# A change to a kernel

A Trainium2 kernel in Tile for eight cores. Each change is traced through the code before it is run; then its result is given, and at the end why.

## The inputs

From the reference program:

~~~python
D_MODEL = 2048
BATCH = 1
SEQ = 256
DEPTH = 1
HEAD_DIM = 128
A_Q_HEADS = 8
A_KV_HEADS = 2
A_REP = A_Q_HEADS // A_KV_HEADS
WINDOW = 128
BLOCK = 128
B_HEADS = 4
D_FF = 5632
ROPE_THETA = 10000.0
EPS = 1e-6
NEG_INF = -1e30
A_Q = A_Q_HEADS * HEAD_DIM
A_KV = A_KV_HEADS * HEAD_DIM
A_WIDTH = A_Q
B_QK = B_HEADS * 2 * HEAD_DIM
B_V = B_HEADS * 2 * HEAD_DIM
B_WIDTH = B_V
GATE_W = 2 * D_MODEL
W_IN_COLS = A_Q + 2 * A_KV + 2 * B_QK + B_V + GATE_W
SPLITS = tuple(np.cumsum([A_Q, A_KV, A_KV, B_QK, B_QK, B_V, D_MODEL])[:].tolist())
kernel_name = "hybrid_gated_window_gqa_diff_attn_macaron"
_drawn_inputs = setup_float32
def setup_float32(seed: int = 0) -> dict:
    key = jax.random.key(0)
    ks = jax.random.split(key, 24)
    L = DEPTH
    def nrm(k, shape, fan_in):
        return jax.random.normal(k, shape, jnp.float32) * (fan_in ** -0.5)
    def gain(k, dim):
        return 1.0 + 0.05 * jax.random.normal(k, (L, dim), jnp.float32)
    return {
        "x": jax.random.normal(ks[0], (BATCH, SEQ, D_MODEL), jnp.float32),
        "ffn1_pre_g": gain(ks[1], D_MODEL),
        "ffn1_w_gate": nrm(ks[2], (L, D_MODEL, D_FF), D_MODEL),
        "ffn1_w_up": nrm(ks[3], (L, D_MODEL, D_FF), D_MODEL),
        "ffn1_w_down": nrm(ks[4], (L, D_FF, D_MODEL), D_FF),
        "ffn1_post_g": gain(ks[5], D_MODEL),
        "mix_pre_g": gain(ks[6], D_MODEL),
        "w_in": nrm(ks[7], (L, D_MODEL, W_IN_COLS), D_MODEL),
        "gate_bias": 0.01 * jax.random.normal(ks[8], (L, GATE_W), jnp.float32),
        "sink_logit": 0.5 * jax.random.normal(ks[9], (L, A_Q_HEADS), jnp.float32),
        "lambda_q1": 0.1 * jax.random.normal(ks[10], (L, HEAD_DIM), jnp.float32),
        "lambda_k1": 0.1 * jax.random.normal(ks[11], (L, HEAD_DIM), jnp.float32),
        "lambda_q2": 0.1 * jax.random.normal(ks[12], (L, HEAD_DIM), jnp.float32),
        "lambda_k2": 0.1 * jax.random.normal(ks[13], (L, HEAD_DIM), jnp.float32),
        "subln_g": gain(ks[14], 2 * HEAD_DIM),
        "w_proj_a": nrm(ks[15], (L, A_WIDTH, D_MODEL), A_WIDTH),
        "w_proj_b": nrm(ks[16], (L, B_WIDTH, D_MODEL), B_WIDTH),
        "w_out": nrm(ks[17], (L, D_MODEL, D_MODEL), D_MODEL),
        "mix_post_g": gain(ks[18], D_MODEL),
        "ffn2_pre_g": gain(ks[19], D_MODEL),
        "ffn2_w_gate": nrm(ks[20], (L, D_MODEL, D_FF), D_MODEL),
        "ffn2_w_up": nrm(ks[21], (L, D_MODEL, D_FF), D_MODEL),
        "ffn2_w_down": nrm(ks[22], (L, D_FF, D_MODEL), D_FF),
        "ffn2_post_g": gain(ks[23], D_MODEL),
    }
def setup_float32(seed=0):
    import zlib
    import numpy as np
    out = dict(_drawn_inputs(seed))
    spreads = {}
    factors = {'gate_bias': 8.0, 'sink_logit': 8.0, 'ffn2_post_g': 3.646}
    for name, (base, spread) in spreads.items():
        noise = np.random.default_rng([zlib.crc32(name.encode()), seed]).standard_normal(out[name].shape)
        drawn = base * np.exp(spread * noise) if base else spread * noise
        out[name] = __import__('jax').numpy.asarray(drawn.astype(out[name].dtype))
    for name, factor in factors.items():
        out[name] = (out[name] * factor).astype(out[name].dtype)
    return out
def setup_inputs():
    return {k: jnp.asarray(v).astype(jnp.bfloat16) for k, v in setup_float32(0).items()}
~~~

## The kernel

This version passes the check below. Parts that the changes do not touch are left out, as marked.

~~~python
import math
import ml_dtypes
import numpy as np
from concourse import bass, mybir
BF = mybir.dt.bfloat16
F32 = mybir.dt.float32
I32 = mybir.dt.int32
ACTF = mybir.ActivationFunctionType
OP = mybir.AluOpType
AX = mybir.AxisListType
GROUPS = [list(range(8))]
D = 2048
EPS = 1e-6
SCALE = 128.0**-0.5
LAM_INIT = 0.8 - 0.6 * math.exp(0.0)
def input_shard_spec():
    ax = ("core_a", "core_b", "hbm")
    spec = {}
    for n in ("ffn1", "ffn2"):
        spec[n + "_w_gate"] = (None, None, ax)
        spec[n + "_w_up"] = (None, None, ax)
        spec[n + "_w_down"] = (None, ax, None)
    spec["w_proj_a"] = (None, None, ax)
    spec["w_proj_b"] = (None, None, ax)
    spec["w_out"] = (None, ax, None)
    spec["sink_logit"] = (None, ax)
    return spec
def _bf16_table():
    t = np.zeros((128, 128 + 16 + 512 + 384), np.float32)
    t[:, 0:128] = np.eye(128)
    t[:, 128:144] = (np.arange(128)[:, None] % 16) == np.arange(16)[None, :]
    i = np.arange(128)
    q, k = i[:, None], i[None, :]
    m = np.zeros((128, 2, 256), np.float32)
    m[:, 0, 128:256] = np.where(k <= q, 0.0, -1e30)
    m[:, 1, 0:128] = np.where(k >= q, 0.0, -1e30)
    t[:, 144:656] = m.reshape(128, 512)
    t[:, 656:1040] = _rope_table()
    return t.astype(ml_dtypes.bfloat16)
def _rope_table():
    pos = np.arange(256, dtype=np.float32)
    inv = (10000.0 ** (-np.arange(0, 128, 2, dtype=np.float32) / 128)).astype(np.float32)
    ang = pos[:, None] * inv[None, :]
    cs = np.stack([np.cos(ang), -np.sin(ang), np.sin(ang)], 1)
    return cs.reshape(2, 128, 3, 64).transpose(1, 0, 2, 3).reshape(128, 384)
def kernel(tc, ins, outs):
    nc = tc.nc
    out = outs[0]
    bft = nc.inline_tensor(_bf16_table(), name="bft")
    f32t = nc.inline_tensor(np.eye(128, dtype=np.float32), name="f32t")
    def after(one, other, sync=False):
        cls = mybir.DependencyClass.Sync if sync else mybir.DependencyClass.NoSync
        tc.add_manual_dep(
            one.ins, other.ins.name, mybir.DependencyInfo(cls, mybir.DependencyReason.DATA), reason="order"
        )
        return one
    with (
        tc.sbuf_pool(name="w", bufs=1) as wp,
        tc.sbuf_pool(name="act", bufs=1) as ap,
        tc.sbuf_pool(name="rot", bufs=2) as rp,
        tc.sbuf_pool(name="one", bufs=1) as rq,
        tc.psum_pool(name="big", bufs=6) as pb,
        tc.psum_pool(name="small", bufs=2) as psm,
        tc.manual_schedule(engines={mybir.EngineType.PE, mybir.EngineType.Activation, mybir.EngineType.DVE, mybir.EngineType.Pool}),
    ):
        def big(shape=(128, 512), dt=F32):
            return pb.tile(list(shape), dt, tag="big", name="big")
        def small(shape, dt=F32):
            return psm.tile(list(shape), dt, tag="small", name="small")
        xs = wp.tile([128, 2, D], BF, tag="xwo", name="xs")
        wg1, wu1, w2 = {}, {}, {}
        def up_loads(n):
            def view(w):
                return ins[n + w][0].rearrange("(kb p) c -> p kb c", p=128)
            vg, vu = view("_w_gate"), view("_w_up")
            todo = []
            for j in range(4):
                ks = slice(4 * j, 4 * j + 4)
                wg1[j] = wp.tile([128, 4, 384], BF, tag=f"wg1_{j}", name=f"wg1_{j}")
                wu1[j] = wp.tile([128, 4, 384], BF, tag=f"wu1_{j}", name=f"wu1_{j}")
                if n == "ffn1" and j == 0:
                    for i in range(2):
                        cs = slice(i * 256, (i + 1) * 256)
                        todo.append((xs[:, :, cs], ins["x"][0, :, cs].rearrange("(x p) c -> p x c", p=128)))
                        for t, v in ((wg1, vg), (wu1, vu)):
                            todo.append((t[j][:, 2 * i : 2 * i + 2, :], v[:, 2 * i : 2 * i + 2, 0:384]))
                    continue
                if n == "ffn1":
                    todo.append(
                        (
                            xs[:, :, j * 512 : (j + 1) * 512],
                            ins["x"][0, :, j * 512 : (j + 1) * 512].rearrange("(x p) c -> p x c", p=128),
                        )
                    )
                todo.append((wg1[j][:], vg[:, ks, 0:384]))
                todo.append((wu1[j][:], vu[:, ks, 0:384]))
            for j in range(4):
                ks = slice(4 * j, 4 * j + 4)
                w2[j] = wp.tile([128, 4, 704], BF, tag=f"w2_{j}", name=f"w2_{j}")
                todo.append((w2[j][:, :, 0:320], vg[:, ks, 384:704]))
                todo.append((w2[j][:, :, 384:704], vu[:, ks, 384:704]))
            return todo
        def up_tail(j):
            nc.gpsimd.tensor_copy(out=w2[j][:, :, 320:384], in_=w2[j][:, :, 640:704])
        wd = {}
        def down_loads(n):
            todo = []
            for j in range(3):
                wd[j] = wp.tile([128, 2, D], BF, tag=f"wd{j}", name=f"wd{j}")
                for i in range(2):
                    k = 2 * j + i
                    np_ = 64 if k == 5 else 128
                    todo.append((wd[j][0:np_, i, :], ins[n + "_w_down"][0, k * 128 : k * 128 + np_, :]))
            return todo
        def load(todo, n=None, trig=None):
            for dst, src in todo[:n]:
                d = nc.sync.dma_start(out=dst, in_=src)
                if trig is not None:
                    after(d, trig, sync=True)
            if n is not None:
                del todo[:n]
        ones = ap.tile([128, 128], BF, name="ones")
        nc.vector.memset(ones[:], 1.0)
        bfc = ap.tile([128, 144], BF, name="bfc")
        nc.sync.dma_start(out=bfc[:], in_=bft[:, 0:144])
        ident = bfc[:, 0:128]
        sel = bfc[:, 128:144]
        rows1 = ap.tile([16, 128], BF, name="rows1")
        nc.scalar.dma_start(out=rows1[:], in_=ins["ffn1_pre_g"][0].rearrange("(a p) -> a p", p=128))
        up1 = up_loads("ffn1")
        load(up1, 15)
        identf_t = ap.tile([128, 128], F32, name="identf")
        nc.sync.dma_start(out=identf_t[:], in_=f32t[:, :])
        identf = identf_t[:]
        load(up1)
        spid = nc.sync.partition_id()
        xo = ap.tile([128, D], BF, tag="fsb1", name="xo")[0:32, :]
        for X in range(2):
            nc.sync.dma_start(
                out=xo[X * 16 : (X + 1) * 16, :], in_=ins["x"][0, bass.ds(spid * 16 + X * 128, 16), :]
            )
        rows = ap.tile([106, 128], BF, name="rows")
        vecs = ["ffn1_pre_g", "ffn1_post_g", "mix_pre_g", "mix_post_g", "ffn2_pre_g", "ffn2_post_g"]
        for i, v in enumerate(vecs):
            nc.gpsimd.dma_start(
                out=rows[i * 16 : (i + 1) * 16, :], in_=ins[v][0].rearrange("(a p) -> a p", p=128)
            )
        gb = ins["gate_bias"]
        for g in range(2):
            nc.sync.dma_start(
                out=rows[96 + 2 * g : 98 + 2 * g, :],
                in_=gb[0, bass.ds(spid * 256 + g * D, 256)].rearrange("(a p) -> a p", p=128),
            )
        nc.gpsimd.dma_start(out=rows[100:102, :], in_=ins["subln_g"][0].rearrange("(a p) -> a p", p=128))
        for i, v in enumerate(["lambda_q1", "lambda_q2", "lambda_k1", "lambda_k2"]):
            nc.gpsimd.dma_start(out=rows[102 + i : 103 + i, :], in_=ins[v][0:1, :])
        sink = ap.tile([128, 1], BF, name="sink")
        nc.gpsimd.dma_start(out=sink[:], in_=ins["sink_logit"][0:1, 0:1].to_broadcast([128, 1]))
        mrt = ap.tile([128, 896], BF, name="mrt")
        mask = mrt[:, 0:512].rearrange("p (a b) -> p a b", a=2)
        rope = mrt[:, 512:896].rearrange("p (x c d) -> p x c d", x=2, c=3)
        load(down_loads("ffn1"))
        nc.sync.dma_start(out=mrt[:], in_=bft[:, 144:1040])
        wi = ins["w_in"]
        def wcols(start, n, k0=0, k1=16):
            return wi[0, k0 * 128 : k1 * 128, bass.ds(start, n)].rearrange("(kb p) c -> p kb c", p=128)
        wqa = wp.tile([128, 16, 192], BF, name="wqa")
        wkb = wp.tile([128, 16, 512], BF, name="wkb")
        qkv_loads = [(wqa[:, k : k + 8, :], wcols(spid * 192, 192, k, k + 8)) for k in (0, 8)]
        for k in range(0, 16, 4):
            for g in range(2):
                qkv_loads.append(
                    (
                        wkb[:, k : k + 4, g * 256 : (g + 1) * 256],
                        wcols((spid // 2) * 256 + 2560 + 1024 * g, 256, k, k + 4),
                    )
                )
        load(qkv_loads, 4)
        nc.gpsimd.memset(wd[2][64:128, 1, :], 0.0)
        for j in range(4):
            up_tail(j)
        onesf = ap.tile([128, 128], F32, name="onesf")
        nc.vector.memset(onesf[:], 1.0)
        epst = ap.tile([128, 1], F32, name="epst")
        nc.vector.memset(epst[:], EPS)
        lnli = ap.tile([128, 1], F32, name="lnli")
        nc.vector.memset(lnli[:], math.log(1.0 - LAM_INIT))
        def act_tables(name):
            nc.scalar.preload_act_table_set(name)
        LN, TANH = "natural_log_exp_and_others", "exp_and_others"
        def rsqrt(dst, src, n, scale, parts=128):
            v = rp.tile([128, 16], F32, tag="nr_v", name="nr_v")[0:parts, 0:n]
            nc.scalar.activation(out=v, in_=src, func=ACTF.Ln, scale=scale, bias=epst[0:parts, :])
            return nc.scalar.activation(out=dst, in_=v, func=ACTF.Exp, scale=-0.5)
        gcol = ap.tile([128, 106], F32, name="gcol")
        def gain(i):
            return gcol[:, i * 16 : (i + 1) * 16].unsqueeze(2).to_broadcast([128, 16, 16])
        act_tables(LN)
        def warm_up(n):
            warm = big()
            for i in range(n):
                nc.tensor.matmul(
                    warm[:], lhsT=ones[:], rhs=ones[:].unsqueeze(1).to_broadcast([128, 4, 128]), start=True, stop=True
                )
        warm_up(5)
        xT = wp.tile([128, 16, 256], BF, tag="xTwq", name="xT")
        sst = ap.tile([128, 2, 4], F32, name="sst")
        r0 = ap.tile([128, 2], F32, name="r0")
        rb = ap.tile([128, 256], F32, tag="rb", name="rb")
        g1col = ap.tile([128, 16], F32, name="g1col")
# ... lines 211 to 226 left out
        def x_squares(j):
            for X in range(2):
                jk = rq.tile([128, 512], BF, tag="junk", name="junk")
                nc.scalar.activation(
                    out=jk[:],
                    in_=xs[:, X, j * 512 : (j + 1) * 512],
                    func=ACTF.Square,
                    accum_out=sst[:, X, j : j + 1],
                )
        def x_stats():
            ssum = ap.tile([128, 2], F32, name="ssum")
            nc.vector.tensor_reduce(out=ssum[:], in_=sst[:], axis=AX.X, op=OP.add)
            rsqrt(r0[:], ssum[:], 2, 1.0 / D)
            act_tables(TANH)
        def x_bcast():
            rbp = small([128, 256])
            for X in range(2):
                rx = rp.tile([128, 128], F32, tag="fg", name="rx")
                nc.vector.tensor_scalar(
                    out=rx[:], in0=onesf[:], scalar1=r0[:, X : X + 1], scalar2=None, op0=OP.mult
                )
                nc.tensor.matmul(
                    rbp[:, X * 128 : (X + 1) * 128], lhsT=rx[:], rhs=identf, start=(X == 0), stop=(X == 1),
                    skip_group_check=True,
                )
            nc.vector.tensor_copy(out=rb[:], in_=rbp[:])
        hT = [ap.tile([128, 256], BF, name=f"hT{i}") for i in range(6)]
        nc.gpsimd.memset(hT[5][64:128, :], 0.0)
        def up_blocks(grp):
            if grp == 0:
                return [(i, g, i) for i in range(3) for g in range(2)]
            return [(0, 0, 3), (0, 1, 3), (1, 0, 4), (1, 1, 4), (2, 0, 5)]
        def up_weight(grp, bank, g, kb):
            j, kk = kb // 4, kb % 4
            if grp == 0:
                return (wu1 if g else wg1)[j][:, kk, bank * 128 : (bank + 1) * 128]
            if bank == 2:
                return w2[j][:, kk, 256:384]
            return w2[j][:, kk, g * 384 + bank * 128 : g * 384 + (bank + 1) * 128]
        def silu(bank_ps, i, c0, n, rbs):
            p0, p1 = (0, 1) if i < 5 else (0, 0)
            np_ = 128 if i < 5 else 64
            us = slice(0, 128) if i < 5 else slice(64, 128)
            gs = slice(0, np_)
            gate, upv = bank_ps[gs, p0, :], bank_ps[us, p1, :]
            if rbs is not None:
                zg = rp.tile([128, 256], BF, tag="zg", name="zg")
                zu = rp.tile([128, 256], BF, tag="zu", name="zu")
# ... lines 275 to 277 left out
            elif i == 5:
                zu = rp.tile([128, 256], BF, tag="zu", name="zu")
                nc.scalar.activation(out=zu[gs, 0:n], in_=upv, func=ACTF.Copy)
                upv = zu[gs, 0:n]
            th = rp.tile([128, 256], BF, tag="th", name="th")
            nc.scalar.activation(out=th[gs, 0:n], in_=gate, func=ACTF.Tanh, scale=0.5)
            ww = rp.tile([128, 256], BF, tag="ww", name="ww")
# ... lines 285 to 301 left out
        def shared(tag, shape):
            return ap.tile(list(shape), BF, tag=tag, name=tag)
        def rows_chunk(ps, lhs_of, rhs_of, n, ks, first, last):
            for k in ks:
                nc.tensor.matmul(ps[:], lhsT=lhs_of(k), rhs=rhs_of(k, n), start=(k == first), stop=(k == last))
        def evac(dst, ps, eng):
            if eng == "a":
                return nc.scalar.activation(out=dst, in_=ps, func=ACTF.Copy)
            return nc.vector.tensor_copy(out=dst, in_=ps)
        def col(f, n):
            return f[:, n * 512 : (n + 1) * 512]
        def down_ops(X):
            return (
                lambda k: hT[k][:, X * 128 : (X + 1) * 128],
                lambda k, n: wd[k // 2][:, k % 2, n * 512 : (n + 1) * 512],
            )
        def a2a(cc, recv, fsb, sem, piece, width=1024):
            cs = slice(piece * width, (piece + 1) * width)
            inc = cc.remote_dma_broadcast_einops(
                recv[:, cs], fsb[:, cs], remote_sem=sem, rearrange="R (S t) f -> S (R t) f"
            )
            trig = cc.last_trigger
            cc.wait_inc(sem, inc, acquire=[recv[:, cs]])
            return trig
        def ag(cc, dst, src, sem, pat="R p f -> S p R f"):
            inc = cc.remote_dma_broadcast_einops(dst, src, remote_sem=sem, repeat=pat)
            trig = cc.last_trigger
            cc.wait_inc(sem, inc, acquire=[dst])
            return trig
        def over_kb(r):
            return r.unsqueeze(1).to_broadcast([128, 16, 16])
        s0 = [ap.tile([128, 16], F32, name=f"s0_{X}") for X in range(2)]
        xg = [ap.tile([128, 16, 16], F32, name=f"xg{X}") for X in range(2)]
        gpp = ap.tile([128, 16], F32, name="gpp")
        def res_prepare(g_post, g_pre):
            nc.gpsimd.tensor_tensor(
                out=gpp[:], in0=gcol[:, g_post * 16 : g_post * 16 + 16],
                in1=gcol[:, g_pre * 16 : g_pre * 16 + 16], op=OP.mult,
            )
            sqs = []
            for X in range(2):
                sq = rp.tile([128, 16, 16], BF, tag="sq0", name="sq0")
                nc.gpsimd.tensor_tensor(out=sq[:], in0=xres[X][:], in1=xres[X][:], op=OP.mult)
                nc.gpsimd.tensor_tensor(out=xg[X][:], in0=xres[X][:], in1=gain(g_pre), op=OP.mult)
                sqs.append(sq)
            return sqs
        def res_stats(sqs):
            for X in range(2):
                ms = small([128, 16])
                for kb in range(16):
                    nc.tensor.matmul(
                        ms[:], lhsT=ones[:], rhs=sqs[X][:, kb, :], start=(kb == 0), stop=(kb == 15)
                    )
                nc.vector.tensor_copy(out=s0[X][:], in_=ms[:])
        class Residual:
            def __init__(self, X, recv, g_post, alpha, coef, pre):
                self.X, self.recv, self.g, self.alpha, self.c, self.pre = X, recv, g_post, alpha, coef * alpha, pre
                self.nq = 3 if pre else 1
            def reduce(self):
                X = self.X
                self.part(0, 16)
            def part(self, k0, k1):
                ks = slice(k0, k1)
                if k0 == 0:
                    self.sq = rq.tile([128, 16, 3, 16], BF, tag="sq", name="sq")
                    self.fg = rp.tile([128, 16, 16], F32, tag="fg", name="fg")
                    if self.pre:
                        self.fgg = ap.tile([128, 16, 16], F32, tag="rb", name="fgg")
# ... lines 370 to 377 left out
                def over_t(g):
                    return g.unsqueeze(2).to_broadcast([128, n, 16])
# ... lines 380 to 391 left out
            def reduce_in(self, parts):
                ms = big((128, 16))
                for k0, k1 in parts:
                    self.part(k0, k1)
                    for kb in range(k0, k1):
                        nc.tensor.matmul(
                            ms[:], lhsT=ones[:], rhs=self.sq[:, kb, 0, :], start=(kb == 0), stop=(kb == 15)
                        )
                r = self.r = rp.tile([128, 16], F32, tag="r", name="r")
                rsqrt(r[:], ms[:], 16, self.alpha * self.alpha / D)
            def stats(self, k0=0, k1=16):
                if k0 == 0:
                    self.ms = big((128, 16))
                for kb in range(k0, k1):
                    nc.tensor.matmul(
                        self.ms[:], lhsT=ones[:], rhs=self.sq[:, kb, 0, :], start=(kb == 0), stop=(kb == 15)
                    )
                if k1 == 16:
                    r = self.r = rp.tile([128, 16], F32, tag="r", name="r")
                    rsqrt(r[:], self.ms[:], 16, self.alpha * self.alpha / D)
            def stats2(self, k0=0, k1=16):
                if k0 == 0:
                    self.ms2 = big((128, 2, 16))
                for kb in range(k0, k1):
                    nc.tensor.matmul(
                        self.ms2[:], lhsT=ones[:], rhs=self.sq[:, kb, 1:3, :], start=(kb == 0), stop=(kb == 15)
                    )
            def hsend(self):
                return ap.tile([128, 256], BF, tag=f"hsend{self.X}", name=f"hsend{self.X}")
            def stream(self, h=None):
                fgg = self.fgg
                nc.vector.scalar_tensor_tensor(
                    out=fgg[:], in0=fgg[:], scalar=self.c, in1=over_kb(self.r[:]), op0=OP.mult, op1=OP.mult
                )
                dst = fgg[:] if h is None else h[:].rearrange("p (k t) -> p k t", k=16)
                self.last = nc.vector.tensor_tensor(out=dst, in0=fgg[:], in1=xg[self.X][:], op=OP.add)
            def scale2(self):
                X, c, r, ms = self.X, self.c, self.r, self.ms2
                u, v, w = (rp.tile([128, 16], F32, tag=t, name=t) for t in "uvw")
# ... lines 431 to 439 left out
                r2 = rp.tile([128, 16], F32, tag="r2", name="r2")
                self.e2 = rsqrt(r2[:], w[:], 16, 1.0 / D)
                return r2
            def normed(self):
                r2, h = self.scale2(), self.hsend()
                self.stream()
                self.last = nc.vector.tensor_tensor(
                    out=h[:].rearrange("p (k t) -> p k t", k=16), in0=self.fgg[:], in1=over_kb(r2[:]), op=OP.mult
                )
                return h
            def update(self, eng=None):
                X, fg, eng = self.X, self.fg, eng or nc.vector
                rc = rp.tile([128, 16], F32, tag="rc", name="rc")
                eng.tensor_scalar(out=rc[:], in0=self.r[:], scalar1=self.c, scalar2=None, op0=OP.mult)
                eng.tensor_tensor(out=fg[:], in0=fg[:], in1=over_kb(rc[:]), op=OP.mult)
                eng.tensor_tensor(out=xres[X][:], in0=xres[X][:], in1=fg[:], op=OP.add)
        banks = [big((128, 2, 256)) for _ in range(3)]
        def xrhs(kb):
            return xT[:, kb, :]
# ... lines 459 to 475 left out
        xres = [ap.tile([128, 16, 16], F32, name=f"xres{X}") for X in range(2)]
# ... lines 477 to 482 left out
        for X in range(2):
            nc.scalar.activation(out=xres[X][:], in_=xop[:, :, X * 16 : (X + 1) * 16], func=ACTF.Copy)
        lp = ap.tile([128, 8], F32, name="lp")
        nc.vector.tensor_tensor(out=lp[:, 0:2], in0=gcol[:, 102:104], in1=gcol[:, 104:106], op=OP.mult)
        hb = ap.tile([128, 4], F32, name="hb")
# ... lines 488 to 502 left out
        nsink = ap.tile([128, 1], F32, name="nsink")
        nc.vector.tensor_scalar(out=nsink[:], in0=sink[:], scalar1=-1.0, scalar2=None, op0=OP.mult)
        act_tables(LN)
        wqb = wp.tile([128, 16, 256], BF, tag="xTwq", name="wqb")
# ... lines 507 to 509 left out
        wgt = wp.tile([128, 16, 512], BF, name="wgt")
# ... lines 511 to 515 left out
        wpa = wp.tile([128, 8, 256], BF, name="wpa")
        wpb = wp.tile([128, 8, 256], BF, name="wpb")
        wo = wp.tile([128, 2, D], BF, tag="xwo", name="wo")
# ... lines 519 to 524 left out
        fsb = [ap.tile([128, D], BF, tag=f"fsb{X}", name=f"fsb{X}") for X in range(2)]
# ... lines 526 to 530 left out
        with tc.collective(
            replica_groups=GROUPS,
            shared_outs=[t[:] for t in (*recv, hall, *kva, oaa, oba)],
            sems=10,
        ) as cc:
# ... lines 536 to 550 left out
            R = [Residual(X, recv[X], 1, 0.5, 0.5, True) for X in range(2)]
            for n in range(4):
# ... lines 553 to 564 left out
                elif n == 2:
                    rows_chunk(ps, lo, ro, n, range(0, 6), 0, 5)
                    h = R[0].normed()
                    evac(col(fsb[1], n), ps[:], "a")
                    ag(cc, hall[:, 0:8, :], h[:], s[4])
                elif n == 0:
                    rows_chunk(ps, lo, ro, n, range(0, 4), 0, 5)
# ... lines 572 to 582 left out
            hc = wp.tile([128, 16, 256], BF, tag="wd0", name="hc")
            scr = wp.tile([128, 4096], BF, tag="wd1", name="scr")
            scr2 = wp.tile([128, 4096], BF, tag="wd2", name="scr2")
            def relayout(X):
                dst, src = hc[:, :, X * 128 : (X + 1) * 128], hall[:, X * 8 : (X + 1) * 8, :]
                for j in range(4):
                    nc.vector.tensor_copy(
                        out=dst[:, 4 * j : 4 * j + 4, :].rearrange("p k (r t) -> p k r t", r=8),
                        in_=src[:, :, 64 * j : 64 * j + 64].rearrange("p r (k t) -> p k r t", k=4),
                    )
            def do_rope(dst, src, H, tab):
                t1 = rq.tile([128, 256], BF, tag="rp1", name="rp1")[:, 0 : H * 128]
                t2 = rq.tile([128, 256], BF, tag="rp2", name="rp2")[:, 0 : H * 128]
                t1 = t1.rearrange("p (h c d) -> p h c d", h=H, c=2)
                t2 = t2.rearrange("p (h c d) -> p h c d", h=H, c=2)
                def t(c):
                    return tab[:, c, :].unsqueeze(1).to_broadcast([128, H, 64])
                nc.vector.tensor_tensor(
                    out=t1, in0=src, in1=t(0).unsqueeze(2).to_broadcast([128, H, 2, 64]), op=OP.mult
                )
                nc.vector.tensor_tensor(out=t2[:, :, 0, :], in0=src[:, :, 1, :], in1=t(1), op=OP.mult)
                nc.vector.tensor_tensor(out=t2[:, :, 1, :], in0=src[:, :, 0, :], in1=t(2), op=OP.mult)
                nc.vector.tensor_tensor(out=dst, in0=t1, in1=t2, op=OP.add)
            def hcd(a, H):
                return a.rearrange("p (h c d) -> p h c d", h=H, c=2)
            vpid = nc.vector.partition_id()
            allT = ap.tile([128, 2, 4, 128], BF, tag="allT", name="allT")
            va = ap.tile([128, 2, 128], BF, name="va")
            vb = scr[:, 0:512].rearrange("p (x c) -> p x c", x=2)
            pay = [ap.tile([128, 192], BF, name=f"pay{X}") for X in range(2)]
            def qkv_a(X):
                hx = slice(X * 128, (X + 1) * 128)
                pa = big((128, 192))
                for kb in range(16):
                    nc.tensor.matmul(
                        pa[:], lhsT=hc[:, kb, hx], rhs=wqa[:, kb, :], start=(kb == 0), stop=(kb == 15)
                    )
                e = nc.scalar.activation(out=pay[X][:], in_=pa[:], func=ACTF.Copy)
                ag(cc, kva[X][:, 0:1536].rearrange("p (r c) -> p r c", r=8), pay[X][:], s[6 + X])
                return e
            def kv_b(X, pk, g, kbs):
                hx = slice(X * 128, (X + 1) * 128)
                for kb in kbs:
                    nc.tensor.matmul(
                        pk[:], lhsT=hc[:, kb, hx], rhs=wkb[:, kb, g * 256 : (g + 1) * 256],
                        start=(kb == 0), stop=(kb == 15),
                    )
            def v_b_out(X, pk):
                nc.scalar.activation(out=vb[:, X], in_=pk[:], func=ACTF.Copy)
            def kb_rope(X, pk):
                rot = rp.tile([128, 256], BF, tag="rot", name="rot")
                do_rope(hcd(rot[:], 2), hcd(pk[:], 2), 2, rope[:, X])
                return rot
            def kb_transpose(X, rot):
                tk = small([128, 256], BF)
                for i in range(2):
                    nc.tensor.transpose(
                        tk[:, i * 128 : (i + 1) * 128], rot[:, i * 128 : (i + 1) * 128], ident
                    )
                nc.scalar.activation(
                    out=allT[:, X, 2:4].rearrange("p a b -> p (a b)"), in_=tk[:], func=ACTF.Copy
                )
            tg = scr[:, 1024:2048].rearrange("p (a b) -> p a b", a=4)
            gbank = {}
            def gate_mm(X, cs):
                if X not in gbank:
                    gbank[X] = big((128, 4, 128))
                for c in cs:
                    for kb in range(16):
                        nc.tensor.matmul(
                            gbank[X][:, c, :], lhsT=wgt[:, kb, c * 128 : (c + 1) * 128],
                            rhs=hc[:, kb, X * 128 : (X + 1) * 128],
                            start=(c == 0 and kb == 0), stop=(c == 3 and kb == 15), skip_group_check=True,
                        )
            def gate_tanh(X):
                for c in range(4):
                    nc.scalar.activation(
                        out=tg[:, c, X * 128 : (X + 1) * 128], in_=gbank[X][:, c, :],
                        func=ACTF.Tanh, scale=0.5, bias=hb[:, c : c + 1],
                    )
            def kva_rope(X):
                raw = rp.tile([128, 256], BF, tag="raw", name="raw")
                nc.vector.tensor_copy(out=raw[:, 0:128], in_=kva[X][:, bass.ds(vpid * 128, 128)])
                nc.vector.tensor_copy(
                    out=raw[:, 128:256], in_=kva[X][:, bass.ds((vpid // 4) * 128 + 1024, 128)]
                )
                nc.vector.tensor_copy(out=va[:, X], in_=kva[X][:, bass.ds((vpid // 4) * 128 + 1280, 128)])
                rota = rp.tile([128, 256], BF, tag="rota", name="rota")
                do_rope(hcd(rota[:], 2), hcd(raw[:], 2), 2, rope[:, X])
                return rota
            def kva_transpose(X, rota):
                tk = small([128, 256], BF)
                for i in range(2):
                    nc.tensor.transpose(
                        tk[:, i * 128 : (i + 1) * 128], rota[:, i * 128 : (i + 1) * 128], ident
                    )
                nc.scalar.activation(
                    out=allT[:, X, 0:2].rearrange("p a b -> p (a b)"), in_=tk[:], func=ACTF.Copy
                )
# ... lines 682 to 692 left out
            h = R[1].normed()
            ag(cc, hall[:, 8:16, :], h[:], s[5])
            load(wqb_loads, 2, R[1].last)
            load(wgt_loads, 2, R[1].last)
            R[1].update(nc.gpsimd)
            sqs = res_prepare(3, 4)
            kv_b(0, pk, 0, range(9, 16))
# ... lines 700 to 712 left out
            hq = ap.tile([128, 16, 128], BF, tag="fsb0", name="hq")
            nc.vector.tensor_copy(out=hq[:], in_=hc[:, :, bass.ds((vpid % 2) * 128, 128)])
            rown = ap.tile([128, 3, 64], BF, name="rown")
# ... lines 716 to 724 left out
            qraw = rq.tile([128, 256], BF, tag="qraw", name="qraw")
            nc.scalar.activation(out=qraw[:], in_=qps[:], func=ACTF.Copy)
            qb = rq.tile([128, 256], BF, tag="qk", name="qk")
# ... lines 728 to 734 left out
            qbT = ap.tile([128, 256], BF, name="qbT")
# ... lines 736 to 759 left out
            sm = ap.tile([128, 16], F32, name="sm")
# ... lines 761 to 767 left out
            sb = ap.tile([128, 16], F32, name="sb")
# ... lines 769 to 774 left out
                nc.scalar.activation(
                    out=pA[:, q, :], in_=sA[:, q, :], func=ACTF.Exp, scale=SCALE, bias=sm[:, 2 + q : 3 + q],
                    accum_out=sm[:, 4 + q : 5 + q],
                )
            nc.scalar.activation(out=sm[:, 6:8], in_=sm[:, 8:10], func=ACTF.Exp)
            eB = scr2[:, 1024:1536].rearrange("p (a b) -> p a b", a=2)
            for m in range(2):
                nc.scalar.activation(
                    out=eB[:, m, :], in_=sB[:, m, :], func=ACTF.Exp, scale=SCALE, bias=sb[:, 2 + m : 3 + m],
                    accum_out=sb[:, 4 + m : 5 + m],
                )
            v_b_out(1, pv)
            nc.vector.tensor_tensor(out=sm[:, 8:10], in0=sm[:, 4:6], in1=sm[:, 6:8], op=OP.add)
            nc.vector.reciprocal(out=sm[:, 10:12], in_=sm[:, 8:10])
            dg = scr2[:, 1536:2048].rearrange("p (a b) -> p a b", a=4)
            for q in range(2):
                nc.vector.tensor_scalar(
                    out=dg[:, q, :], in0=ident, scalar1=sm[:, 10 + q : 11 + q], scalar2=None, op0=OP.mult
                )
            nc.vector.reciprocal(out=sb[:, 6:8], in_=sb[:, 4:6])
            nc.vector.tensor_scalar(out=dg[:, 2, :], in0=ident, scalar1=sb[:, 6:7], scalar2=None, op0=OP.mult)
            nc.vector.tensor_scalar(
                out=dg[:, 3, :], in0=ident, scalar1=sb[:, 7:8], scalar2=lp[:, 5:6], op0=OP.mult, op1=OP.mult
            )
            gate_mm(0, (2, 3))
            tA = small([128, 2, 256])
            for k in range(2):
                for q in range(2):
                    nc.tensor.matmul(
                        tA[:, k, q * 128 : (q + 1) * 128], lhsT=pA[:, q, k * 128 : (k + 1) * 128],
                        rhs=dg[:, q, :], start=(k == 0 and q == 0), stop=(k == 1 and q == 1),
                        skip_group_check=True,
                    )
            pAT = scr2[:, 512:1024].rearrange("p (a b) -> p a b", a=2)
            nc.scalar.activation(out=pAT, in_=tA[:], func=ACTF.Copy)
            gate_mm(1, (0,))
            tB = small([128, 2, 128])
            for k in range(2):
                for m in range(2):
                    nc.tensor.matmul(
                        tB[:, k, :], lhsT=eB[:, m, k * 128 : (k + 1) * 128], rhs=dg[:, 2 + m, :],
                        start=(k == 0 and m == 0), stop=(k == 1 and m == 1), skip_group_check=True,
                    )
            pBT = scr2[:, 2304:2560].rearrange("p (a b) -> p a b", a=2)
            nc.vector.tensor_copy(out=pBT, in_=tB[:])
            oA = big((128, 256))
            for k in range(2):
                nc.tensor.matmul(
                    oA[:], lhsT=va[:, k], rhs=pAT[:, k, :],
                    start=(k == 0), stop=(k == 1),
                )
            oAs = ap.tile([128, 256], BF, tag="ys0", name="oAs")
            tr = nc.vector.tensor_copy(out=oAs[:], in_=oA[:])
            ag(cc, oaa[:], oAs[:], s[8])
            load(up2, 1, tr)
            gate_mm(1, (1,))
            oB = big((128, 2, 128))
            for m in range(2):
                for k in range(2):
                    nc.tensor.matmul(
                        oB[:, m, :], lhsT=vb[:, k, m * 128 : (m + 1) * 128], rhs=pBT[:, k, :],
                        start=(m == 0 and k == 0), stop=(m == 1 and k == 1), skip_group_check=True,
                    )
            gate_mm(1, (2,))
            jb = scr2[:, 2560:2816].rearrange("p (a b) -> p a b", a=2)
            nc.scalar.activation(out=jb, in_=oB[:], func=ACTF.Square)
            ob2 = small([128, 128])
            for m in range(2):
                nc.tensor.matmul(ob2[:], lhsT=ones[:], rhs=jb[:, m, :], start=(m == 0), stop=(m == 1))
            obl = scr2[:, 2816:3072].bitcast(F32)
            obr = scr2[:, 3072:3328].bitcast(F32)
            nc.scalar.activation(out=obl, in_=ob2[:], func=ACTF.Ln, scale=1.0 / 256, bias=epst[:])
            nc.scalar.activation(out=obr, in_=obl, func=ACTF.Exp, scale=-0.5, bias=lnli[:])
            act_tables(TANH)
            oBs = ap.tile([128, 256], BF, tag="ys1", name="oBs")
            for m in range(2):
                tr = nc.vector.scalar_tensor_tensor(
                    out=oBs[:, m * 128 : (m + 1) * 128], in0=oB[:, m, :], scalar=gcol[:, 100 + m : 101 + m],
                    in1=obr, op0=OP.mult, op1=OP.mult,
                )
            ag(cc, oba[:], oBs[:], s[9])
            load(up2, 3, tr)
            gate_tanh(0)
            gate_mm(1, (3,))
            gate_tanh(1)
            act_tables(LN)
            uA = scr[:, 3072:3584].rearrange("p (a b) -> p a b", a=2)
            uB = scr[:, 3584:4096].rearrange("p (a b) -> p a b", a=2)
            mT = ap.tile([128, 2, 256], BF, tag="allT", name="mT")
            obv = oba[:].rearrange("p (h x) (m t) -> p h x m t", x=2, m=2)
            def proj_a(X):
                ts_ = slice(X * 128, (X + 1) * 128)
                pA_ps = big((128, 2, 128))
                for c in range(2):
                    for k in range(8):
                        nc.tensor.matmul(
                            pA_ps[:, c, :], lhsT=wpa[:, k, c * 128 : (c + 1) * 128], rhs=oaa[:, k, ts_],
                            start=(c == 0 and k == 0), stop=(c == 1 and k == 7), skip_group_check=True,
                        )
                nc.vector.scalar_tensor_tensor(
                    out=uA[:, :, ts_], in0=tg[:, 0:2, ts_], scalar=1.0, in1=pA_ps[:], op0=OP.add, op1=OP.mult
                )
            def proj(X, cs=(0, 1)):
                ts_ = slice(X * 128, (X + 1) * 128)
                for c in cs:
                    pB_ps = big((128, 128))
                    for hm in range(8):
                        nc.tensor.matmul(
                            pB_ps[:], lhsT=wpb[:, hm, c * 128 : (c + 1) * 128],
                            rhs=obv[:, hm // 2, X, hm % 2, :], start=(hm == 0), stop=(hm == 7),
                        )
                    nc.vector.scalar_tensor_tensor(
                        out=uB[:, c, ts_], in0=tg[:, 2 + c, ts_], scalar=1.0, in1=pB_ps[:], op0=OP.add, op1=OP.mult
                    )
                    nc.vector.tensor_tensor(
                        out=mT[:, c, ts_], in0=uA[:, c, ts_], in1=uB[:, c, ts_], op=OP.add
                    )
            proj_a(0)
            proj_a(1)
            res_stats(sqs)
            proj(0)
            proj(1, (0,))
        fsb = [ap.tile([128, D], BF, tag=f"fsb{X}", name=f"fsb{X}") for X in range(2)]
        recv = [shared(f"sh_r{X}", [128, D]) for X in range(2)]
        hall2 = shared("sh_h", [128, 16, 256])
        rbx = shared("ys1", [128, 256])
        with tc.collective(
            replica_groups=GROUPS,
            shared_outs=[recv[0][:], recv[1][:], hall2[:], rbx[:]],
            sems=7,
        ) as cc:
            s = cc.sems
            def wout(X, n):
                ps = big()
                rows_chunk(
                    ps, lambda k: mT[:, k, X * 128 : (X + 1) * 128],
                    lambda k, n: wo[:, k, n * 512 : (n + 1) * 512], n, range(2), 0, 1,
                )
                e = evac(col(fsb[X], n), ps[:], "a")
                if n % 2:
                    a2a(cc, recv[X], fsb[X], s[2 * X + n // 2], n // 2)
                return e
            R = [Residual(X, recv[X], 3, 0.5, 1.0, True) for X in range(2)]
            down2 = down_loads("ffn2")
            for n in range(4):
                e = wout(0, n)
            proj(1, (1,))
            load(up2, 3, e)
            warm_up(2)
            R[0].part(0, 8)
            warm_up(1)
            R[0].stats(0, 8)
            R[0].part(8, 16)
            R[0].stats2(0, 8)
            R[0].stats(8, 16)
            wout(1, 0)
            R[0].stats2(8, 16)
            h = R[0].hsend()
            R[0].stream(h)
            ag(cc, hall2[:, 0:8, :], h[:], s[4])
            for n in range(1, 4):
                wout(1, n)
            r2 = R[0].scale2()
            load(up2, trig=R[0].e2)
            r2s = r2[:].bitcast(BF)
            ag(cc, rbx[:].rearrange("p (r t) -> p r t", r=8), r2s, s[6])
            R[0].update()
            rbs = rbx[:].bitcast(F32)
            warm_up(5)
            def up_bank(X, grp, b, banks, kbs):
                up_mm(
                    grp, banks, lambda kb: hall2[:, X * 8 : (X + 1) * 8, kb * 16 : (kb + 1) * 16], kbs, b
                )
            for X in range(2):
                for grp in range(2):
                    banks = [big((128, 2, 128)) for _ in range(3)]
                    for b in range(3):
                        if X == 0 and grp == 0 and b == 0:
                            up_bank(X, grp, b, banks, range(16))
                            R[1].reduce()
                            up_bank(X, grp, 1, banks, range(6))
                            R[1].stats()
                            up_bank(X, grp, 1, banks, range(6, 12))
                            R[1].stats2()
                            h = R[1].normed()
                            ag(cc, hall2[:, 8:16, :], h[:], s[5])
                            R[1].update()
                            load(down2, trig=R[1].last)
                            for j in range(4):
                                up_tail(j)
                            nc.gpsimd.memset(wd[2][64:128, 1, :], 0.0)
                            act_tables(TANH)
                        elif X == 0 and grp == 0 and b == 1:
                            up_bank(X, grp, b, banks, range(12, 16))
                        else:
                            up_bank(X, grp, b, banks, range(16))
                        silu(banks[b], grp * 3 + b, X * 128, 128, None if X else rbs)
            act_tables(LN)
        recv2 = [shared(f"sh_kv{X}", [128, D]) for X in range(2)]
        yall = [shared(t, [128, 8, 256]) for t in ("sh_oa", "sh_ob")]
        with tc.collective(
            replica_groups=GROUPS,
            shared_outs=[recv2[0][:], recv2[1][:], yall[0][:], yall[1][:]],
            sems=8,
        ) as cc:
            s = cc.sems
            fsb = [ap.tile([128, D], BF, tag=f"fsb{X}", name=f"fsb{X}") for X in range(2)]
            R = [Residual(X, recv2[X], 5, 0.5, 0.5, False) for X in range(2)]
            def finish(X):
                t = R[X].fg
                nc.vector.scalar_tensor_tensor(
                    out=t[:], in0=t[:], scalar=R[X].c, in1=over_kb(R[X].r[:]), op0=OP.mult, op1=OP.mult
                )
                yb = rq.tile([128, 2, 16, 8], BF, tag="yb", name="yb")
                nc.vector.tensor_tensor(
                    out=yb[:],
                    in0=t[:].rearrange("p (k j) t -> p j t k", j=2),
                    in1=xres[X][:].rearrange("p (k j) t -> p j t k", j=2),
                    op=OP.add,
                )
                ty = small([128, 2, 128], BF)
                for j in range(2):
                    nc.tensor.transpose(ty[:, j, :], yb[:, j, :, :].rearrange("p t k -> p (t k)"), ident)
                ys = ap.tile([128, 256], BF, tag=f"ys{X}", name=f"ys{X}")
                nc.vector.tensor_copy(out=ys[:], in_=ty[:].rearrange("p a b -> p (a b)"))
                view = out[0, X * 128 : (X + 1) * 128, :].rearrange("(r t) (k f) -> (t k) r f", t=16, k=8)
                for i in range(1 + X):
                    n = 128 // (1 + X)
                    ps_ = slice(i * n, (i + 1) * n)
                    ag(cc, yall[X][ps_], ys[ps_], s[5 + X + i])
                    nc.sync.dma_start(out=view[ps_], in_=yall[X][ps_])
            for X in range(2):
                lo, ro = down_ops(X)
                for n in range(4):
                    if X == 1 and n == 3:
                        for i in range(2):
                            ps = big((128, 256))
                            rows_chunk(
                                ps, lo, lambda k, n: ro(k, n)[:, i * 256 : (i + 1) * 256], n, range(0, 6), 0, 5
                            )
                            evac(col(fsb[X], n)[:, i * 256 : (i + 1) * 256], ps[:], "da"[i])
                        a2a(cc, recv2[X], fsb[X], s[4], 3, 512)
                        continue
                    ps = big()
                    rows_chunk(ps, lo, ro, n, range(0, 6), 0, 5)
                    evac(col(fsb[X], n), ps[:], "ad"[n % 2])
                    if n == 1 or (n == 3 and X == 0):
                        a2a(cc, recv2[X], fsb[X], s[2 * X + n // 2], n // 2)
                    elif X == 1 and n > 1:
                        a2a(cc, recv2[X], fsb[X], s[n + 1], n, 512)
                    if X == 1 and n == 0:
                        R[0].part(0, 8)
                    if X == 1 and n == 1:
                        R[0].part(8, 16)
                        R[0].stats()
                    if X == 1 and n == 2:
                        finish(0)
            R[1].reduce_in([(0, 12), (12, 16)])
            finish(1)
~~~

## The check

Each version is built for the chip and then run in the instruction-level simulator with its race detector on. The run must end, and the outputs must be finite and agree with the reference within bounds. A version can fail by a data race, a semaphore race, a deadlock, NaN or inf, wrong values, a read of memory that it has not written, or a refusal by the build. The simulator fills memory that was never written with NaN and refuses most reads of bytes that still belong to an earlier tile. Tile gives a tile its slot at its first write; tiles of one tag take their slots in the order in which the code first writes them, while other ready work may be reordered; a deadlock over slots is found when the kernel is built.

## Change 1, to the kernel above

~~~diff
--- before.py
+++ after.py
@@ -2,6 +2,8 @@
 import ml_dtypes
 import numpy as np
 from concourse import bass, mybir
+from concourse.libnrt import CoreAddress, get_dma_mask_from_physical
+from concourse.replica_groups import logical_to_physical_core_id
 BF = mybir.dt.bfloat16
 F32 = mybir.dt.float32
 I32 = mybir.dt.int32
@@ -998,11 +1000,21 @@
                 ys = ap.tile([128, 256], BF, tag=f"ys{X}", name=f"ys{X}")
                 nc.vector.tensor_copy(out=ys[:], in_=ty[:].rearrange("p a b -> p (a b)"))
                 view = out[0, X * 128 : (X + 1) * 128, :].rearrange("(r t) (k f) -> (t k) r f", t=16, k=8)
-                for i in range(1 + X):
-                    n = 128 // (1 + X)
-                    ps_ = slice(i * n, (i + 1) * n)
-                    ag(cc, yall[X][ps_], ys[ps_], s[5 + X + i])
-                    nc.sync.dma_start(out=view[ps_], in_=yall[X][ps_])
+                to_rank0(yall[X], ys, s[5 + X])
+                nc.sync.dma_start(out=view, in_=yall[X][:])
+            def to_rank0(dst, src, sem):
+                for arm in tc.SwitchCoreId([mybir.EngineType.Pool], n=128):
+                    me = arm.logical % 8
+                    def mask(r):
+                        a, b = (logical_to_physical_core_id(arm.logical - me + q) for q in (r, 0))
+                        return get_dma_mask_from_physical(a, b)
+                    to = CoreAddress.from_physical(logical_to_physical_core_id(arm.logical - me))
+                    cc.remote_dma(
+                        dst[:, me, :], src[:], remote_sem=sem, pid=to.pnc, routing_id=to.rid,
+                        dma_engine_mask=mask(me),
+                    )
+                    if me == 0:
+                        cc.wait_inc(sem, sum(mask(r).bit_count() for r in range(8)), acquire=[dst[:]])
             for X in range(2):
                 lo, ro = down_ops(X)
                 for n in range(4):
~~~

### Trace

1. The diff, hunk by hunk.
   - Imports: `CoreAddress`, `get_dma_mask_from_physical` and `logical_to_physical_core_id` are added. No memory is touched.
   - `finish(X)`: the loop of `1 + X` calls to `ag(cc, yall[X][ps_], ys[ps_], s[5 + X + i])`, each followed by an output DMA, is removed. In its place stand one `to_rank0(yall[X], ys, s[5 + X])` and one `nc.sync.dma_start(out=view, in_=yall[X][:])`.
   - `to_rank0`: a new function with a per-core switch on Pool, a `cc.remote_dma` into `dst[:, me, :]`, and a `cc.wait_inc` under `if me == 0`.
   - Buffers: `yall[0]` (tag `sh_oa`), `yall[1]` (tag `sh_ob`), `ys0` and `ys1`. Semaphores: `s[5]`, `s[6]`; `s[7]` falls out of use. No PSUM bank or new tile is involved.

2. Names and definition order. `to_rank0` is defined after `finish`, and `finish` is first called inside the later `for X` loop at X == 1, n == 2. By then the closure name is bound. `cc` is the third collective's handle in both functions. This closes.

3. Shapes. `ys` is [128, 256] and `dst[:, me, :]` is [128, 256] of a [128, 8, 256] tile. For me = 0, 3 and 7 the destination columns are 0:256, 768:1024 and 1792:2048, so the eight senders write disjoint slices and fill all 2048 columns. The output view for X = 0 takes out rows 0:128 with r = 8, t = 16, k = 8 and f = 256, giving (t k) = 128 partitions by 8 by 256. That matches `yall[X][:]`. For X = 1 the former halves n = 64 covered the same 128 partitions that one DMA now covers. The shapes close.

4. Destination choice. `arm.logical - me` is the first core of its group of eight: logical 5 gives 5 - 5 = 0, and logical 13 gives 13 - 5 = 8. The destination is therefore rank 0 of the group for every arm, and `dst` on ranks 1 to 7 is named by no send. With n=128 arms, the arms 0 to 7 serve one chip's eight cores.

5. Semaphores. Does another use share `s[5]` or `s[6]`? The chunk exchanges use `s[2 * X + n // 2]`, which gives s[0], s[1] and, for X = 1, n = 1, s[2]. X = 1, n = 2 uses `s[n + 1]` = s[3], and the last one uses s[4]. So s[5] belongs to X = 0 alone and s[6] to X = 1 alone, and each is below `sems=8`. No two waits share a count.

6. Is the wait's target equal to the increments? Sender r uses `mask(r)`, and rank 0 waits for the sum of `mask(r).bit_count()` over r = 0..7, with the same helper arguments: the physical id of r and the physical id of 0. The sum matches if each engine in a mask posts one increment. The Trainium skill describes each participating engine posting its own +1 after its data for a local DMA; for this remote call's accounting it does not say. The printed code shows no disagreement on rank 0, and nothing here makes another rank wait for something that never comes.

7. Does rank 0 read correctly? `wait_inc(sem, ..., acquire=[dst[:]])` acquires the whole tile after all eight sends, and the following SP DMA reads `yall[X][:]` under that tile's tracking. On rank 0 the bytes have a writer and a wait, so the read closes there.

8. Do the other ranks read correctly? The line `nc.sync.dma_start(out=view, in_=yall[X][:])` stands outside the switch, which names only `mybir.EngineType.Pool`. It has no `me == 0` guard, so all eight cores issue it on SP.
   On rank 3, the Pool arm sends `ys` to rank 0's columns 768:1024 and executes no `wait_inc`. Then SP reads rank 3's own `yall[0]`, all 128 partitions by 2048 columns.

9. Who writes those bytes on rank 3 under the name `yall[0]`? The only writer left is `cc.remote_dma(dst[:, me, :], ...)`, and step 4 showed that it targets rank 0. The removed `ag` was `remote_dma_broadcast_einops` with pattern `"R p f -> S p R f"`, which delivered every rank's `ys` to every rank. Its removal also takes away the `wait_inc` that acquired the tile on ranks 1 to 7. No local instruction writes `yall`.

10. What do the bytes hold on rank 3? `yall = [shared(t, [128, 8, 256]) for t in ("sh_oa", "sh_ob")]` allocates new tiles under these tags. The earlier collective lists `oaa` and `oba`, filled by `ag(cc, oaa[:], oAs[:], s[8])` and `ag(cc, oba[:], oBs[:], s[9])`. Their tile lines are left out, but the tags point to `oaa` and `oba` as the previous holders. Under either reading, the bytes are another tile's data or never written: they were not written under `yall`. The check refuses such a read.

11. Could it be harmless because only rank 0's output is compared? That would excuse wrong contents in `out` of ranks 1 to 7. It would not excuse the read itself, which every core's simulation performs. Whether the comparison covers every core is not printed, and if the read were let through, ranks 1 to 7 would store finite stale attention data to `out`.

12. Remaining neighbours. `ys0` and `ys1` have no later writer after `finish`, so a sender that does not wait for its own send overwrites nothing. `yall[0]` and `yall[1]` are separate tiles, so the X = 1 send does not touch the X = 0 output read. Removing the half split for X = 1 only makes the single wait cover both halves.

13. Weighing. Rank 0's path holds up as far as the printed lines go: disjoint slices, one semaphore per X, and a full acquire before the store. The fault is on ranks 1 to 7, where the unguarded SP store reads a tile that no instruction writes on that core. It occurs on every schedule and comes first at `finish(0)`. Wrong values on those ranks rank second, if the stale read were allowed. The expected first failure is the read of bytes not written for this tile; the doubt is whether the remote calls' bookkeeping counts the tile as written on all cores and only rank 0's result is compared.

Verdict before the run: it reads memory that it has not written, or goes out of bounds (chance of passing: 27 in 100).

### Result

The version read memory that it had not written, or went out of bounds.

~~~text
concourse.bass_interp.WorkerFailure: Worker process crashed during simulation: 2 (exit code 1), 3 (exit code 1), 4 (exit code 1), 5 (exit code 1), 6 (exit code 1), 7 (exit code 1), 8 (exit code 1)
Worker 2 raised RuntimeError: Attempt to read data for sbuf tensor sh_oa_2201 (id: 252) accessed memory that's potentially conflicting with
- sh_oa_609 (line 305, id: 107)
(The other workers' errors are in this exception's `raised`, and on stderr.)
~~~

## Trying a fix

Steps 8 to 10 found it: `sh_oa_2201` is `yall[0]`, `sh_oa_609` the earlier holder, likely `oaa`. Workers 2 to 8 fit ranks 1 to 7. The unguarded store must run only on rank 0, for X = 1 also, inside the arm that announces the count.

~~~diff
--- before.py
+++ after.py
@@ -1001,8 +1001,7 @@
                 nc.vector.tensor_copy(out=ys[:], in_=ty[:].rearrange("p a b -> p (a b)"))
                 view = out[0, X * 128 : (X + 1) * 128, :].rearrange("(r t) (k f) -> (t k) r f", t=16, k=8)
-                to_rank0(yall[X], ys, s[5 + X])
-                nc.sync.dma_start(out=view, in_=yall[X][:])
-            def to_rank0(dst, src, sem):
-                for arm in tc.SwitchCoreId([mybir.EngineType.Pool], n=128):
+                to_rank0(yall[X], ys, s[5 + X], view)
+            def to_rank0(dst, src, sem, view):
+                for arm in tc.SwitchCoreId([mybir.EngineType.Pool, mybir.EngineType.SP], n=128):
                     me = arm.logical % 8
                     def mask(r):
@@ -1016,4 +1015,5 @@
                     if me == 0:
                         cc.wait_inc(sem, sum(mask(r).bit_count() for r in range(8)), acquire=[dst[:]])
+                        nc.sync.dma_start(out=view, in_=dst[:])
             for X in range(2):
                 lo, ro = down_ops(X)
~~~

The SP store now exists only where `me == 0`, after the acquire of all eight slices, so ranks 1 to 7 read nothing from `yall`. The switch must now branch two engines, and arms without an SP instruction must build. The other doubts are the increment total that rank 0 waits for, which the first fault may have hidden, and whether the check compares `out` on ranks 1 to 7, which they no longer write. A pass is somewhat more likely than not. Chance of passing: 60 in 100.

The patched version passed the check.

The pass confirms that rank 0's total is reached and its store follows in its arm, and that two engines in the switch build. It suggests that `out` on ranks 1 to 7 is not compared, as nothing writes it there now. The store need not stand in the arm that announces the count: after the join it would wait for the same count, so long as only rank 0 issued it. The patch cures the fault and gives up only those stores; the patched version was not run on a chip. That `sh_oa_609` is `oaa` remains a guess at left-out lines.

## Why change 1 failed

The check states the rule: a tile gets its slot at its first write, and the simulator refuses most reads of bytes that still belong to an earlier tile. Before the change, the eight cores' `ag` calls together delivered all eight slices to every core, and each core's `wait_inc` acquired them for the store.

The `wait_inc` under `me == 0` could not replace that on ranks 1 to 7. It executes nothing, and the join only pads their count, so a later read's wait is met without any data.

The trace in hindsight. Steps 8 and 9 decided it: the DMA has no `me == 0` guard, and every send lands on rank 0. Step 10 named the likely earlier holder of the tag. The result settles step 13's first doubt: the bookkeeping did not count the tile as written on the other cores. Step 11's question is answered only indirectly: the patched version passes although ranks 1 to 7 store nothing, so their `out` is likely not compared. Step 6 left the count on rank 0 open; the patched version keeps those lines and ends. Step 11's "finite" stale data was a guess.

To carry over. When a broadcast to all cores becomes a send to one core, check every later read of the destination tile on the cores that no longer receive, especially reads outside the per-core arm.
